# Transformer block: banded attention, multiscale pooling, memory cross-attention, 256 tokens

A Trainium2 kernel in Tile, and a series of changes to it. Each change is traced through the code, then its result is given.

The kernel walks one list of 648 weight subs; step `i` runs `firsts[i]`, splits the weights of sub `i + 3` into high and low F32R parts, queues a load, runs `tasks[i]`, and then issues the matmuls of sub `i`. Every weight product is accumulated in PSUM as high×high, high×low and low×high terms, while Scalar and Vector empty the banks and GpSimd computes the inverse square roots. PSUM banks are handed out by the Python list `free_banks` through `bank` and `done`. SBUF tiles share slots by tag (`uw`, `d`, `v`, `m0` to `m5`, `A0`, `A1`, `Y` and others), and Tile gives a slot to a tile at its first write and orders reads and writes with semaphores. The step numbers passed to `at` and `first_at` therefore decide which tile of a tag is written first and whether its predecessor has been read by then.

## The reference

~~~python
import jax, jax.numpy as jnp
from jax import lax
import numpy as np
D_MODEL = 4096
BATCH = 1
SEQ = 256
DEPTH = 1
CHUNK = 64
N_LEFT_CHUNKS = 8
BAND = N_LEFT_CHUNKS + 1
A_WIDTH = D_MODEL // 2
A_HEAD_DIM = 128
A_HEADS = A_WIDTH // A_HEAD_DIM
REL_MAX = 128
REL_SIZE = REL_MAX + CHUNK
B_WIDTH = D_MODEL - A_WIDTH
POOL_WINDOWS = (2, 4, 8, 16)
B_GROUPS = len(POOL_WINDOWS)
B_GROUP_DIM = B_WIDTH // B_GROUPS
MIX_WIDTH = A_WIDTH + B_WIDTH
IN_COLS = 4 * A_WIDTH + 2 * B_WIDTH
XA_HEADS = 4
XA_HEAD_DIM = D_MODEL // 16
XA_WIDTH = XA_HEADS * XA_HEAD_DIM
N_MEM = 256
EPS = 1e-6
NEG_INF = -1e30
kernel_name = "hybrid_chunked_attn_multiscale_pool_block"
def rmsnorm(x, g):
    xf = x.astype(jnp.float32)
    y = xf * lax.rsqrt(jnp.mean(xf * xf, axis=-1, keepdims=True) + EPS)
    return (y * g.astype(jnp.float32)).astype(x.dtype)
def chunked_rel_attention(q, k, v, rel_bias):
    b, s, h, dh = q.shape
    nc = s // CHUNK
    qc = (q * (dh ** -0.5)).reshape(b, nc, CHUNK, h, dh)
    pad = ((0, 0), (N_LEFT_CHUNKS * CHUNK, 0), (0, 0), (0, 0))
    kp = jnp.pad(k, pad).reshape(b, nc + N_LEFT_CHUNKS, CHUNK, h, dh)
    vp = jnp.pad(v, pad).reshape(b, nc + N_LEFT_CHUNKS, CHUNK, h, dh)
    band_idx = jnp.arange(nc)[:, None] + jnp.arange(BAND)[None, :]
    kb = kp[:, band_idx].reshape(b, nc, BAND * CHUNK, h, dh)
    vb = vp[:, band_idx].reshape(b, nc, BAND * CHUNK, h, dh)
    scores = jnp.einsum('bcqhd,bckhd->bchqk', qc, kb).astype(jnp.float32)
    qi = jnp.arange(CHUNK)[:, None]
    kj = jnp.arange(BAND * CHUNK)[None, :]
    dist = qi + N_LEFT_CHUNKS * CHUNK - kj
    rel_idx = jnp.clip(dist, -(CHUNK - 1), REL_MAX) + (CHUNK - 1)
    bias = rel_bias[:, rel_idx].astype(jnp.float32)
    key_chunk = jnp.arange(nc)[:, None] + jnp.repeat(jnp.arange(BAND), CHUNK)[None, :] - N_LEFT_CHUNKS
    valid = (key_chunk >= 0)[None, :, None, None, :]
    scores = jnp.where(valid, scores + bias[None, None], NEG_INF)
    probs = jax.nn.softmax(scores, axis=-1).astype(v.dtype)
    out = jnp.einsum('bchqk,bckhd->bcqhd', probs, vb)
    return out.reshape(b, s, h * dh)
def multiscale_pool(u, w_pool, pool_scale):
    b, s, c = u.shape
    uf = u.astype(jnp.float32)
    cs = jnp.pad(jnp.cumsum(uf, axis=1), ((0, 0), (1, 0), (0, 0)))
    t = jnp.arange(s)
    groups = []
    for gi, w in enumerate(POOL_WINDOWS):
        lo, hi = gi * B_GROUP_DIM, (gi + 1) * B_GROUP_DIM
        start = jnp.maximum(t + 1 - w, 0)
        count = (t + 1 - start).astype(jnp.float32)
        mean = (cs[:, 1:, lo:hi] - cs[:, start, lo:hi]) / count[None, :, None]
        groups.append(mean - uf[:, :, lo:hi])
    d = jnp.stack(groups, axis=2).astype(u.dtype)
    y = jnp.einsum('bsgi,gio->bsgo', d, w_pool).reshape(b, s, c)
    return y * pool_scale
def mixer_sublayer(x, g_pre, w_in, rel_bias, w_pool, pool_scale, w_out, g_post):
    b, s, _ = x.shape
    h = rmsnorm(x, g_pre)
    proj = h @ w_in
    q, k, v, gate_a, u_b, gate_b = jnp.split(
        proj, [A_WIDTH, 2 * A_WIDTH, 3 * A_WIDTH, 4 * A_WIDTH, 4 * A_WIDTH + B_WIDTH], axis=-1)
    shp = (b, s, A_HEADS, A_HEAD_DIM)
    att = chunked_rel_attention(q.reshape(shp), k.reshape(shp), v.reshape(shp), rel_bias)
    y_a = att * jax.nn.silu(gate_a)
    y_b = multiscale_pool(u_b, w_pool, pool_scale) * jax.nn.silu(gate_b)
    y = jnp.concatenate([y_a, y_b], axis=-1) @ w_out
    return x + rmsnorm(y, g_post)
def memory_xattn_sublayer(x, m, g_pre, w_xq, w_xk, w_xv, w_xo, g_post):
    b, s, _ = x.shape
    h = rmsnorm(x, g_pre)
    q = (h @ w_xq).reshape(b, s, XA_HEADS, XA_HEAD_DIM) * (XA_HEAD_DIM ** -0.5)
    k = (m @ w_xk).reshape(b, m.shape[1], XA_HEADS, XA_HEAD_DIM)
    v = (m @ w_xv).reshape(b, m.shape[1], XA_HEADS, XA_HEAD_DIM)
    scores = jnp.einsum('bshd,bmhd->bhsm', q, k).astype(jnp.float32)
    probs = jax.nn.softmax(scores, axis=-1).astype(v.dtype)
    out = jnp.einsum('bhsm,bmhd->bshd', probs, v).reshape(b, s, XA_WIDTH)
    return x + rmsnorm(out @ w_xo, g_post)
def setup_inputs(seed: int = 0) -> dict:
    key = jax.random.key(seed)
    ks = jax.random.split(key, 18)
    f32 = jnp.float32
    def nrm(k, shape, scale):
        return jax.random.normal(k, shape, f32) * scale
    def gain(k, shape):
        return 1.0 + 0.05 * jax.random.normal(k, shape, f32)
    return {
        "x": nrm(ks[0], (BATCH, SEQ, D_MODEL), 1.0),
        "mem": nrm(ks[1], (BATCH, N_MEM, D_MODEL), 1.0),
        "g_mix_pre": gain(ks[2], (DEPTH, D_MODEL)),
        "w_in": nrm(ks[3], (DEPTH, D_MODEL, IN_COLS), D_MODEL ** -0.5),
        "rel_bias": nrm(ks[4], (DEPTH, A_HEADS, REL_SIZE), 0.5),
        "w_pool": nrm(ks[5], (DEPTH, B_GROUPS, B_GROUP_DIM, B_GROUP_DIM), B_GROUP_DIM ** -0.5),
        "pool_scale": gain(ks[6], (DEPTH, B_WIDTH)),
        "w_out": nrm(ks[7], (DEPTH, MIX_WIDTH, D_MODEL), MIX_WIDTH ** -0.5),
        "g_mix_post": gain(ks[8], (DEPTH, D_MODEL)),
        "g_xa_pre": gain(ks[9], (DEPTH, D_MODEL)),
        "g_mem": gain(ks[10], (DEPTH, D_MODEL)),
        "w_xq": nrm(ks[11], (DEPTH, D_MODEL, XA_WIDTH), D_MODEL ** -0.5),
        "w_xk": nrm(ks[12], (DEPTH, D_MODEL, XA_WIDTH), D_MODEL ** -0.5),
        "w_xv": nrm(ks[13], (DEPTH, D_MODEL, XA_WIDTH), D_MODEL ** -0.5),
        "w_xo": nrm(ks[14], (DEPTH, XA_WIDTH, D_MODEL), XA_WIDTH ** -0.5),
        "g_xa_post": gain(ks[15], (DEPTH, D_MODEL)),
    }
def reference(x, mem, g_mix_pre, w_in, rel_bias, w_pool, pool_scale, w_out, g_mix_post,
              g_xa_pre, g_mem, w_xq, w_xk, w_xv, w_xo, g_xa_post):
    for layer in range(DEPTH):
        x = mixer_sublayer(x, g_mix_pre[layer], w_in[layer], rel_bias[layer], w_pool[layer],
                           pool_scale[layer], w_out[layer], g_mix_post[layer])
        m = rmsnorm(mem, g_mem[layer])
        x = memory_xattn_sublayer(x, m, g_xa_pre[layer], w_xq[layer], w_xk[layer], w_xv[layer],
                                  w_xo[layer], g_xa_post[layer])
    return x
_drawn_inputs = setup_inputs
def setup_inputs(seed=0):
    import zlib
    import numpy as np
    out = dict(_drawn_inputs(seed))
    spreads = {}
    factors = {}
    for name, (base, spread) in spreads.items():
        noise = np.random.default_rng([zlib.crc32(name.encode()), seed]).standard_normal(out[name].shape)
        drawn = base * np.exp(spread * noise) if base else spread * noise
        out[name] = __import__('jax').numpy.asarray(drawn.astype(out[name].dtype))
    for name, factor in factors.items():
        out[name] = (out[name] * factor).astype(out[name].dtype)
    return out
~~~

## The kernel

This version passes the check below.

~~~python
from contextlib import ExitStack
import numpy as np
import concourse.bass as bass
import concourse.tile as tile
from concourse import mybir
from concourse._compat import with_exitstack
from concourse.masks import make_identity
F32 = mybir.dt.float32
F32R = mybir.dt.float32r
AF = mybir.ActivationFunctionType
OP = mybir.AluOpType
AX = mybir.AxisListType
P = 128
S = 256
D = 4096
KT = D // P
NH = 16
HD = 128
XH = 4
XHD = 256
CHUNK = 64
REL_MAX = 128
EPS = 1e-6
SUB = 1024
WINDOWS = (2, 4, 8, 16)
NEG_INF = -1e30
G_MIX_PRE, G_MIX_POST, G_XA_PRE, G_MEM, G_XA_POST = 0, 32, 64, 96, 128
POOL_SCALE = 160
INV_COUNT = 176
NVEC = INV_COUNT + 4 * 16
XV_REST = 24
XO_HEAD = 6
OUT_HEAD = 4
def stream_order():
    def cols(kind, c):
        return [[(kind, c, 8 * s + i) for i in range(8)] for s in range(KT // 8)]
    def strip(kind, g, k):
        return [(kind, g, k), (kind, g, k + 1)]
    def pool(g):
        return [[("pool", g, c + j, i) for j in range(2) for i in range(4)] for c in (0, 2)]
    subs = []
    for hg in range(4):
        subs += [strip("v", hg, k) for k in range(0, KT, 2)]
        for h in range(4 * hg, 4 * hg + 4):
            for c in (h, 16 + h, 48 + h):
                subs += cols("in", c)
    xv = [strip("xv", 0, k) for k in range(0, KT, 2)]
    for g in range(4):
        for j, c in enumerate([64 + 4 * g + j for j in range(4)] + [80 + 4 * g + j for j in range(4)]):
            subs += cols("in", c)
            if j % 2 if g else j == 7:
                subs.append(xv.pop(0))
        if g < 3:
            subs += pool(g)
    subs += xv
    for k in range(0, KT, 8):
        if k == 16:
            subs += pool(3)
        subs += [[("out", c, k + i) for i in range(8)] for c in range(OUT_HEAD)]
    for c in range(OUT_HEAD, KT):
        subs += cols("out", c)
    for k in range(0, KT, 2):
        subs += [[("xk", k)], [("xk", k + 1)]]
        if k < XV_REST:
            subs += [strip("xv", 1, k)]
    for c in range(8):
        subs += cols("xq", c)
    subs += [strip("xv", 1, k) for k in range(XV_REST, KT, 2)]
    for k in (0, 4):
        for c in range(0, XO_HEAD, 2):
            subs += [[("xo", c + j, k + i) for j in range(2) for i in range(4)]]
    for c in range(XO_HEAD, KT):
        subs += [[("xo", c, i) for i in range(8)]]
    return subs
@with_exitstack
def block_kernel(ctx: ExitStack, tc: tile.TileContext, x, mem, ws, relb, vecs, out):
    nc = tc.nc
    subs = stream_order()
    n = len(subs)
    LA = 3
    WB = LA + 1
    RAWB = 4
    XB = 3
    MB = 6
    const = ctx.enter_context(tc.tile_pool(name="const", bufs=1))
    big = ctx.enter_context(tc.tile_pool(name="big", bufs=1))
    wpool = ctx.enter_context(tc.tile_pool(name="wpool", bufs=1))
    xin = ctx.enter_context(tc.tile_pool(name="xin", bufs=XB))
    com = ctx.enter_context(tc.tile_pool(name="com", bufs=1))
    psum = ctx.enter_context(tc.tile_pool(name="psum", bufs=1, space=bass.MemoryType.PSUM))
    ctx.enter_context(tc.manual_schedule())
    free_banks = [f"b{j}" for j in range(8)]
    owner = {}
    def bank(name):
        tag = free_banks.pop(0)
        t = psum.tile([P, 512], F32, tag=tag, name=name)
        owner[id(t)] = (tag, t)
        return t
    def done(t):
        free_banks.append(owner.pop(id(t))[0])
    def buf(tag, shape, name, dtype=F32, bufs=1):
        return com.tile(shape, dtype, tag=tag, name=name, bufs=bufs)
    tasks, firsts = {}, {}
    def at(i, f, *a):
        tasks.setdefault(i, []).append((f, a))
    def first_at(i, f, *a):
        firsts.setdefault(i, []).append((f, a))
    def halves(name):
        t = [big.tile([P, 16, 512], F32R, tag=f"A{j}", name=f"{name}{j}") for j in range(2)]
        def part(kt, k=1):
            return t[kt // 16][:, kt % 16:kt % 16 + k, :]
        return part
    def pairs(ap):
        return ap.rearrange("p (a b) -> p a b", b=S)
    raws, Hs, Ls = {}, {}, {}
    def load_sub(s, cuts=1):
        if s < n:
            raws[s] = wpool.tile([P, SUB], F32, tag="raw", name="raw", bufs=RAWB)
            w = SUB // cuts
            for j in range(cuts):
                nc.sync.dma_start(raws[s][:, j * w:j * w + w], ws[s][:, j * w:j * w + w])
    def split_sub(s, cuts=1):
        if s >= n:
            return
        r = raws.pop(s)
        h = wpool.tile([P, SUB], F32R, tag="wh", name="wh", bufs=WB)
        l = wpool.tile([P, SUB], F32R, tag="wl", name="wl", bufs=WB)
        w = SUB // cuts
        for j in range(cuts):
            c = slice(j * w, j * w + w)
            nc.scalar.copy(h[:, c], r[:, c])
            nc.vector.tensor_sub(l[:, c], r[:, c], h[:, c].bitcast(F32))
        Hs[s], Ls[s] = h, l
    def load_x(src, c, store, tag, eng=None):
        store[c] = xin.tile([P, 2, S], F32, tag=tag, name=tag, bufs=XB)
        (eng or nc.sync).dma_start(store[c], src[c])
    def split_act(dst, src, g):
        nc.scalar.activation(dst[:, :S], src, AF.Copy, scale=g)
        nc.vector.scalar_tensor_tensor(dst[:, S:], src, g, dst[:, :S].bitcast(F32), op0=OP.mult, op1=OP.subtract)
    class Rms:
        def __init__(self, name):
            self.name = name
            self.acc = None
        def square(self, src):
            if self.acc is None:
                self.acc = buf("acc", [P, 2, S], f"acc_{self.name}")
                nc.scalar.activation(self.acc, src, AF.Square)
                self.sq = None
            else:
                self.sq = buf("sq", [P, 2, S], "sq", bufs=2)
                nc.scalar.activation(self.sq, src, AF.Square)
        def add(self):
            if self.sq is not None:
                nc.vector.tensor_add(self.acc, self.acc, self.sq)
                self.sq = None
        def sums(self, src=None, first=True, last=True):
            if first:
                self.p = bank("ms")
            src = self.acc if src is None else src
            for t in range(2):
                for j in range(2):
                    nc.tensor.matmul(self.p[:, t:t + 1], src[:, j, t * P:(t + 1) * P], ones[:, 0:1],
                                     start=first and t + j == 0, stop=last and j == 1, skip_group_check=True)
        def root(self):
            v = const.tile([P, 2], F32, name=f"v_{self.name}")
            nc.vector.tensor_scalar(v, self.p[:, 0:2], 1.0 / D, EPS, op0=OP.mult, op1=OP.add)
            done(self.p)
            self.r = const.tile([P, 2], F32, name=f"r_{self.name}")
            nc.gpsimd.tensor_tensor(out=self.r, in0=v, in1=half, op=OP.pow)
            self.dg = buf("dg", [P, 2, P], "dg")
            for t in range(2):
                nc.vector.tensor_scalar(self.dg[:, t, :], ident, self.r[:, t:t + 1], None, op0=OP.mult)
        def spread(self):
            self.q = bank("mr")
            nc.tensor.matmul(self.q[:, :S], ones, self.dg.rearrange("p a b -> p (a b)"), start=True, stop=True)
        def keep(self):
            self.R = buf("R", [P, S], f"R_{self.name}", bufs=2)
            nc.scalar.copy(self.R, self.q[:, :S])
            done(self.q)
        def all_at(self, i):
            at(i, self.sums)
            first_at(i + 1, self.root)
            at(i + 2, self.spread)
            first_at(i + 3, self.keep)
    def mm_cols(acc, H, L, kk, X, first, last):
        w = slice(kk * P, kk * P + P)
        nc.tensor.matmul(acc, H[:, w], X, start=first, stop=last, skip_group_check=True)
        nc.tensor.matmul(acc[:, :S], L[:, w], X[:, :S], start=False, stop=last, skip_group_check=True)
    def mm_strip(accs, H, L, kk, X, first, last):
        w = slice(kk * 512, kk * 512 + 512)
        for t in range(2):
            xh = X[:, t * P:(t + 1) * P]
            xl = X[:, S + t * P:S + (t + 1) * P]
            nc.tensor.matmul(accs[t], xh, H[:, w], start=first, stop=False)
            nc.tensor.matmul(accs[t], xl, H[:, w], start=False, stop=False)
            nc.tensor.matmul(accs[t], xh, L[:, w], start=False, stop=last)
    def mm_xk(accs, H, L, X, first, last):
        for j in range(8):
            o = accs[j // 2][:, (j % 2) * S:(j % 2) * S + S]
            w = slice(j * P, j * P + P)
            nc.tensor.matmul(o, H[:, w], X[:, :S], start=first and j % 2 == 0, stop=False, skip_group_check=True)
            nc.tensor.matmul(o, H[:, w], X[:, S:], start=False, stop=False, skip_group_check=True)
            nc.tensor.matmul(o, L[:, w], X[:, :S], start=False, stop=last, skip_group_check=True)
    def gather(acc, dst):
        t = buf("t1", [P, S], "t1", bufs=2)
        nc.scalar.copy(t, acc[:, S:])
        nc.vector.tensor_add(dst, acc[:, :S], t)
        done(acc)
    accs = {}
    where = {}
    for i, s in enumerate(subs):
        for t in s:
            where.setdefault(t[:-1], {})[t[-1]] = i
    def begin(*key):
        return min(where[key].values())
    def end(*key):
        return max(where[key].values())
    xch = {}
    rx = Rms("x")
    def x_prep(c):
        for j in range(2):
            kt = 2 * c + j
            split_act(xHL(kt)[:, 0, :], xch[c][:, j, :], gv[:, G_MIX_PRE + kt:G_MIX_PRE + kt + 1])
    def x_stat(c):
        rx.square(xch.pop(c))
        rx.add()
    rx.all_at(KT // 2 - LA + 2)
    hd = {}
    def head_v(hg):
        v = buf("v", [P, 2, 512], "v")
        a = accs.pop(("v", hg))
        for t in range(2):
            nc.scalar.activation(v[:, t, :], a[t], AF.Copy, scale=rx.r[:, t:t + 1])
            done(a[t])
        hd["v", hg] = v
    def scaled(key, dst, R):
        s = buf("t2", [P, S], "t2")
        gather(accs.pop(key), s)
        nc.vector.tensor_mul(dst, s, R.R)
    def head_qk(h, j):
        if j == 0:
            hd["qk", h] = buf("m0", [P, 2, S], "qk")
        scaled(("in", 16 * j + h), hd["qk", h][:, j, :], rx)
    def head_bias(h):
        hd["b", h] = buf("m1", [P, 512], "rb")[:, :384]
        nc.sync.dma_start(hd["b", h], relb[h])
    def head_scores(h):
        p = bank("sc")
        qk = hd.pop(("qk", h))
        nc.tensor.matmul(p[:, 0:P], qk[:, 0, 0:P], qk[:, 1, 0:P], start=True, stop=True)
        nc.tensor.matmul(p[:, P:384], qk[:, 0, P:S], qk[:, 1, :], start=True, stop=True)
        hd["s", h] = p
    parts = (slice(0, P), slice(P, 384))
    def head_max(h):
        e, p = buf("m2", [P, 512], "pr")[:, :384], hd.pop(("s", h))
        nc.vector.scalar_tensor_tensor(e, p[:, :384], HD ** -0.5, hd.pop(("b", h)), op0=OP.mult, op1=OP.add)
        done(p)
        st = buf("st", [P, 8], "st", bufs=2)
        for t, c in enumerate(parts):
            nc.vector.reduce_max(st[:, t:t + 1], e[:, c], axis=AX.X)
        nc.vector.tensor_scalar(st[:, 2:4], st[:, 0:2], -1.0, None, op0=OP.mult)
        hd["p", h] = e, st
    def head_exp(h):
        e, st = hd["p", h]
        for t, c in enumerate(parts):
            nc.scalar.activation(e[:, c], e[:, c], AF.Exp, bias=st[:, 2 + t:3 + t], accum_out=st[:, 4 + t:5 + t])
    def head_soft(h):
        e, st = hd.pop(("p", h))
        nc.vector.reciprocal(st[:, 6:8], st[:, 4:6])
        for t, c in enumerate(parts):
            nc.vector.tensor_scalar(e[:, c], e[:, c], st[:, 6 + t:7 + t], None, op0=OP.mult)
        hd["p", h] = e
    def head_turn(h):
        p, e = bank("pt"), hd.pop(("p", h))
        for j in range(3):
            nc.tensor.transpose(p[:, j * P:(j + 1) * P], e[:, j * P:(j + 1) * P], ident)
        hd["pt", h] = p
    def head_turned(h):
        t, p = buf("m3", [P, 512], "ptc")[:, :384], hd.pop(("pt", h))
        nc.scalar.copy(t, p[:, :384])
        done(p)
        hd["pt", h] = t
    def head_att(h):
        p, v, t = bank("at"), hd["v", h // 4], hd.pop(("pt", h))
        c = slice((h % 4) * P, (h % 4) * P + P)
        nc.tensor.matmul(p[:, :S], v[:, 0, c], t[:, 0:S], start=True, stop=False, skip_group_check=True)
        nc.tensor.matmul(p[:, P:S], v[:, 1, c], t[:, S:384], start=False, stop=True, skip_group_check=True)
        hd["at", h] = p
    ge = {}
    def silu_in(key):
        ge[key] = buf("ge", [P, 2, S], "ge")
        scaled(key, ge[key][:, 0, :], rx)
    def silu_exp(key):
        t = ge[key]
        nc.scalar.activation(t[:, 1, :], t[:, 0, :], AF.Exp, scale=-1.0)
    def silu(key, dst, scale=None):
        t = ge.pop(key)
        g, e = t[:, 0, :], t[:, 1, :]
        nc.vector.tensor_scalar(e, e, 1.0, None, op0=OP.add)
        nc.vector.reciprocal(e, e)
        if scale is None:
            nc.vector.tensor_mul(dst, g, e)
        else:
            nc.vector.scalar_tensor_tensor(dst, g, scale, e, op0=OP.mult, op1=OP.mult)
    def head_gate(h):
        hd["g", h] = buf("m5", [P, 512], "sg")[:, :S]
        silu(("in", 48 + h), hd["g", h])
    def head_y(h):
        p = hd.pop(("at", h))
        nc.vector.tensor_mul(yT["y"][:, h, :], p[:, :S], hd.pop(("g", h)))
        done(p)
    for hg in range(4):
        at(end("v", hg) + 1, head_v, hg)
    for h in range(NH):
        eq, ek, eg = (end("in", c) for c in (h, 16 + h, 48 + h))
        at(eq + 1, head_bias, h)
        at(eq + 1, head_qk, h, 0)
        at(ek + 1, head_qk, h, 1)
        at(ek + 3, head_scores, h)
        at(ek + 4, head_max, h)
        at(eg + 1, silu_in, ("in", 48 + h))
        at(ek + 6, head_exp, h)
        at(eg + 2, silu_exp, ("in", 48 + h))
        at(ek + 7, head_soft, h)
        at(eg + 4, head_gate, h)
        at(ek + 9, head_turn, h)
        at(ek + 10, head_turned, h)
        at(ek + 12, head_att, h)
        at(ek + 13, head_y, h)
    pg = {}
    def pool_u(g, c):
        if "uw" not in pg:
            pg["uw"] = buf("uw", [P, 8, S + 16], "uw")
            nc.vector.memset(pg["uw"][:, :, 0:16], 0.0)
        scaled(("in", 64 + 4 * g + c), pg["uw"][:, c, 16:], rx)
    def pool_sum(g, b, j):
        step, o = 1 << j, 4 + 2 * (1 - j % 2)
        src = pg["uw"][:, o:o + 2, :] if j else pg["uw"][:, 2 * b:2 * b + 2, :]
        o = 4 + 2 * (j % 2)
        nc.vector.tensor_add(pg["uw"][:, o:o + 2, 16:], src[:, :, 16:], src[:, :, 16 - step:S + 16 - step])
    def pool_d(g, b):
        if b == 0:
            pg["d", g] = buf("d", [P, 4, 512], "d", dtype=F32R)
        u = pg["uw"][:, 2 * b:2 * b + 2, :]
        o = 4 + 2 * (g % 2)
        w = pg["uw"][:, o:o + 2, :]
        f = buf("f", [P, 2, 16], "f")
        ic = gv[:, INV_COUNT + 16 * g:INV_COUNT + 16 * g + 16][:, None, :].to_broadcast([P, 2, 16])
        nc.vector.tensor_mul(f, w[:, :, 16:32], ic)
        d = w[:, :, 16:]
        nc.vector.scalar_tensor_tensor(d, d, 1.0 / WINDOWS[g], u[:, :, 16:], op0=OP.mult, op1=OP.subtract)
        nc.vector.tensor_sub(d[:, :, 0:16], f, u[:, :, 16:32])
    def pool_split(g, b):
        o = 4 + 2 * (g % 2)
        d = pg["uw"][:, o:o + 2, 16:]
        hl = pg["d", g][:, 2 * b:2 * b + 2, :]
        nc.scalar.copy(hl[:, :, :S], d)
        nc.vector.tensor_sub(hl[:, :, S:], d, hl[:, :, :S].bitcast(F32))
    def pool_gate(g, c):
        if c == 0:
            pg["g", g] = buf("v", [P, 4, S], "pg")
        k = POOL_SCALE + 4 * g + c
        silu(("in", 80 + 4 * g + c), pg["g", g][:, c, :], gv[:, k:k + 1])
    def pool_y(g, c):
        s = buf("t2", [P, S], "t2")
        gather(accs.pop(("pool", g, c)), s)
        nc.vector.tensor_mul(yT["y"][:, 16 + 4 * g + c, :], s, pg["g", g][:, c, :])
    for g in range(4):
        for c in range(4):
            at(end("in", 64 + 4 * g + c) + 1, pool_u, g, c)
            at(end("in", 80 + 4 * g + c) + 1, silu_in, ("in", 80 + 4 * g + c))
            at(end("in", 80 + 4 * g + c) + 2, silu_exp, ("in", 80 + 4 * g + c))
            at(end("in", 80 + 4 * g + c) + (10 if g == 3 and c == 3 else 3), pool_gate, g, c)
            at(end("pool", g, c) + 1, pool_y, g, c)
        for b in range(2):
            e = end("in", 64 + 4 * g + 3)
            slots = [e + k for k in ((2, 3, 4, 6, 8), (10, 11, 12, 14, 15))[b]]
            for j in range(g + 1):
                at(slots[j], pool_sum, g, b, j)
            at(slots[g + 1], pool_d, g, b)
            at(slots[g + 1] + 1, pool_split, g, b)
    mch, mHL = {}, {}
    rm = Rms("m")
    count = [0]
    def m_prep(kt, stat):
        mHL[kt] = buf(f"m{count[0] % MB}", [P, 512], "mhl", dtype=F32R)
        count[0] += 1
        split_act(mHL[kt], mch[kt // 2][:, kt % 2, :], gv[:, G_MEM + kt:G_MEM + kt + 1])
        if kt % 2:
            c = mch.pop(kt // 2)
            if stat:
                rm.square(c)
    def m_pass(slots, stat=False):
        for kt, i, j in slots:
            if kt % 2 == 0:
                at(j, load_x, mem, kt // 2, mch, "min")
            at(i, m_prep, kt, stat)
            if stat and kt % 2:
                at(i + 1, rm.add)
    lead = {k: 2 if k >= KT - 2 else 3 if k >= KT - 4 else 4 for k in range(KT)}
    m_pass([(k, i - lead[k], i - lead[k] - 3) for k, i in sorted(where["xv", 0].items())], True)
    rm.all_at(end("xv", 0) + 3)
    m_pass([(k, i - 3, i - 6) for k, i in sorted(where["xk",].items())])
    m_pass([(k, i - 2, i - 4) for k, i in sorted(where["xv", 1].items()) if k >= XV_REST])
    kv = {}
    def xk_keep():
        kv["k"] = buf("d", [P, 8, S], "k")
        for j, a in enumerate(accs.pop(("xk",))):
            nc.vector.tensor_mul(kv["k"][:, 2 * j:2 * j + 2, :], pairs(a), rm.R[:, None, :].to_broadcast([P, 2, S]))
            done(a)
    def xv_keep(s):
        if s == 0:
            kv["v"] = buf("uw", [P, 8, S], "xv")
        for t, a in enumerate(accs.pop(("xv", s))):
            o = 4 * t + 2 * s
            nc.scalar.activation(kv["v"][:, o:o + 2, :], pairs(a), AF.Copy, scale=rm.r[:, t:t + 1])
            done(a)
    at(end("xk") + 1, xk_keep)
    for s in range(2):
        at(end("xv", s) + (1 if s else 4), xv_keep, s)
    yT = {}
    ry = Rms("y")
    def y_split(kt):
        if kt == 0:
            yT["hl"] = halves("yHL")
        dst, y = yT["hl"](kt, 2), yT["y"][:, kt:kt + 2, :]
        nc.scalar.copy(dst[:, :, :S], y)
        nc.vector.tensor_sub(dst[:, :, S:], y, dst[:, :, :S].bitcast(F32))
    for c in range(KT // 2):
        at(begin("out", 0) + (min(c - 3, -1) if c < 4 else c - 4 if c < 14 else c - 3), y_split, 2 * c)
    def out_keep(c):
        if c == 0:
            yT["x2"] = big.tile([P, KT, S], F32, tag="Y", name="x2")
        gather(accs.pop(("out", c)), yT["x2"][:, c, :])
    def out_sq(c):
        ry.square(yT["x2"][:, c:c + 2, :])
    def out_add(c):
        ry.add()
        for k in (c, c + 1):
            nc.vector.tensor_scalar(yT["x2"][:, k, :], yT["x2"][:, k, :], gv[:, G_MIX_POST + k:G_MIX_POST + k + 1],
                                    None, op0=OP.mult)
    for c in range(KT):
        at(end("out", c) + 1, out_keep, c)
        if c % 2:
            at(end("out", c) + 2, out_sq, c - 1)
            at(end("out", c) + 3, out_add, c - 1)
    e_out = end("out", KT - 1)
    ry.all_at(e_out + 5)
    x2c, h2 = {}, {}
    r2 = Rms("2")
    def x2_sum(c):
        if c == 0:
            h2["hl"] = halves("h2HL")
        t = yT["x2"][:, 2 * c:2 * c + 2, :]
        nc.vector.tensor_mul(t, t, ry.R[:, None, :].to_broadcast([P, 2, S]))
        nc.vector.tensor_add(t, t, x2c.pop(c))
    def x2_split(c):
        r2.square(yT["x2"][:, 2 * c:2 * c + 2, :])
        for kt in (2 * c, 2 * c + 1):
            split_act(h2["hl"](kt)[:, 0, :], yT["x2"][:, kt, :], gv[:, G_XA_PRE + kt:G_XA_PRE + kt + 1])
        r2.add()
    b = e_out + 8
    room = begin("xq", 0) - b
    for c in range(KT // 2):
        i = b + (c * room) // (KT // 2)
        at(i - 4, load_x, x, c, x2c, "xin")
        at(i, x2_sum, c)
        at(i + 1, x2_split, c)
    r2.all_at(begin("xq", 0) + 1)
    xa = {}
    def xq_keep(c):
        if c == 0:
            xa["qe"] = buf("v", [P, 2, 512], "qe")
        scaled(("xq", c), xa["qe"][:, 0, (c % 2) * S:(c % 2) * S + S], r2)
    sc = XHD ** -0.5
    def xa_scores(h):
        p, q, k = bank("xs"), pairs(xa["qe"][:, 0, :]), kv["k"]
        for i in range(2):
            for j in range(2):
                nc.tensor.matmul(p[:, i * S:(i + 1) * S], q[:, j, i * P:(i + 1) * P], k[:, 2 * h + j, :],
                                 start=j == 0, stop=j == 1)
        xa["s", h] = p
    def xa_max(h):
        xa["st"] = buf("st", [P, 8], "xst", bufs=2)
        nc.vector.reduce_max(xa["st"][:, 0:2], pairs(xa["s", h]), axis=AX.X)
        nc.vector.tensor_scalar(xa["st"][:, 2:4], xa["st"][:, 0:2], -sc, None, op0=OP.mult)
    def xa_exp(h):
        p, e, st = xa.pop(("s", h)), pairs(xa["qe"][:, 1, :]), xa["st"]
        for i in range(2):
            nc.scalar.activation(e[:, i, :], p[:, i * S:(i + 1) * S], AF.Exp, bias=st[:, 2 + i:3 + i], scale=sc,
                                 accum_out=st[:, 4 + i:5 + i])
        done(p)
        xa["e", h] = e, st
    def xa_soft(h):
        e, st = xa.pop(("e", h))
        nc.vector.reciprocal(st[:, 6:8], st[:, 4:6])
        for i in range(2):
            nc.vector.tensor_scalar(e[:, i, :], e[:, i, :], st[:, 6 + i:7 + i], None, op0=OP.mult)
        xa["p", h] = e
    def xa_turn(h):
        p, e = bank("xt"), xa.pop(("p", h))
        for j in range(2):
            for i in range(2):
                nc.tensor.transpose(p[:, j * S + i * P:j * S + (i + 1) * P], e[:, i, j * P:(j + 1) * P], ident)
        xa["pt", h] = p
    def xa_turned(h):
        t, p = buf(("ge", "xt")[h % 2], [P, 2, S], "xtc"), xa.pop(("pt", h))
        nc.scalar.copy(t, pairs(p))
        done(p)
        xa["pt", h] = t
    def xa_att(h):
        p, t = bank("xat"), xa.pop(("pt", h))
        for d in range(2):
            for j in range(2):
                v = kv["v"][:, 4 * j + h, d * P:(d + 1) * P]
                nc.tensor.matmul(p[:, d * S:(d + 1) * S], v, t[:, j, :], start=j == 0, stop=j == 1)
        xa["at", h] = p
    def xa_out(h):
        if h == 0:
            xa["o"] = big.tile([P, 8, 512], F32R, tag="A1", name="xoHL")
        a = xa.pop(("at", h))
        p, o = pairs(a), xa["o"][:, 2 * h:2 * h + 2, :]
        nc.scalar.copy(o[:, :, :S], p)
        nc.vector.tensor_sub(o[:, :, S:], p, o[:, :, :S].bitcast(F32))
        done(a)
    for c in range(8):
        at(end("xq", c) + (1 if c else 2), xq_keep, c)
    e = end("xq", 7)
    for h in range(XH):
        i = end("xq", 2 * h + 1)
        at(i + 2, xa_scores, h)
        first_at(i + 3, xa_max, h)
        at(i + 3, xa_exp, h)
        first_at(i + 4, xa_soft, h)
    for h in (0, 1):
        i = end("xq", 2 * h + 1)
        at(i + 5, xa_turn, h)
        first_at(i + 6, xa_turned, h)
        at(e + 1, xa_att, h)
        first_at(e + 2, xa_out, h)
    at(e + 1, xa_turn, 2)
    first_at(e + 2, xa_turned, 2)
    at(e + 5, xa_turn, 3)
    first_at(e + 6, xa_turned, 3)
    e = end("xv", 1)
    for h in (2, 3):
        at(e + 2, xa_att, h)
        first_at(e + 3, xa_out, h)
    rz = Rms("z")
    def xo_keep(c):
        if c == 0:
            yT["y2"] = big.tile([P, KT, S], F32, tag="A0", name="y2")
        gather(accs.pop(("xo", c)), yT["y2"][:, c, :])
    def xo_sq(c):
        rz.square(yT["y2"][:, c:c + 2, :])
    def xo_add(c):
        if c < KT - 2:
            rz.add()
        for k in (c, c + 1):
            nc.vector.tensor_scalar(yT["y2"][:, k, :], yT["y2"][:, k, :], gv[:, G_XA_POST + k:G_XA_POST + k + 1],
                                    None, op0=OP.mult)
    for c in range(KT):
        e = end("xo", c) + 1
        at(e, xo_keep, c)
        if c % 2 and c < KT - 1:
            at(e + 1, xo_sq, c - 1)
            first_at(e + 2, xo_add, c - 1)
    def finish():
        xo_sq(KT - 2)
        rz.sums(rz.sq, first=False)
        rz.root()
        rz.spread()
        xo_add(KT - 2)
        R = rz.q[:, :S][:, None, :]
        y, z = yT["y2"], yT["x2"]
        def scale(a, b):
            nc.vector.tensor_mul(y[:, a:b, :], y[:, a:b, :], R.to_broadcast([P, b - a, S]))
        def add(eng, a, b):
            eng.tensor_add(y[:, a:b, :], y[:, a:b, :], z[:, a:b, :])
            (nc.scalar if eng is nc.gpsimd else nc.sync).dma_start(out[:, a:b, :], y[:, a:b, :])
        v, g = nc.vector, nc.gpsimd
        plan = ((scale, 0, 2), (add, v, 0, 2), (scale, 2, 4), (scale, 4, 8), (add, g, 4, 8), (add, v, 2, 4),
                (scale, 8, 12), (scale, 12, 16), (add, g, 12, 16), (add, v, 8, 12), (scale, 16, 20),
                (scale, 20, 24), (add, g, 20, 24), (add, v, 16, 20), (scale, 24, 28), (add, g, 24, 26),
                (scale, 28, 32), (add, v, 26, 28), (add, v, 28, 30), (add, v, 30, 32))
        for f, *a in plan:
            f(*a)
        done(rz.q)
    at(n - 1, lambda: rz.sums(last=False))
    at(n, finish)
    def mm(i):
        H, L = Hs.pop(i), Ls.pop(i)
        for kk, t in enumerate(subs[i]):
            kind, key, kt = t[0], t[:-1], t[-1]
            first, last = kt == 0, kt == {"pool": 3, "xo": 7}.get(kind, KT - 1)
            if kind == "xk":
                if first:
                    accs[key] = [bank("xk") for _ in range(4)]
                mm_xk(accs[key], H, L, mHL[kt], first, last)
                continue
            strip = kind in ("v", "xv")
            if first:
                accs[key] = [bank("va"), bank("vb")] if strip else bank("acc")
            if kind == "xv":
                X = mHL[kt]
            elif kind in ("v", "in"):
                X = xHL(kt)[:, 0, :]
            elif kind == "pool":
                X = pg["d", key[1]][:, kt, :]
            elif kind == "out":
                X = yT["hl"](kt)[:, 0, :]
            elif kind == "xq":
                X = h2["hl"](kt)[:, 0, :]
            else:
                X = xa["o"][:, kt, :]
            (mm_strip if strip else mm_cols)(accs[key], H, L, kk, X, first, last)
    gv = const.tile([P, NVEC], F32, name="gv")
    nc.sync.dma_start(gv, vecs)
    load_x(x, 0, xch, "xin", nc.scalar)
    load_sub(0, 2)
    for s in range(1, RAWB):
        if s < XB:
            load_x(x, s, xch, "xin")
        load_sub(s)
    ident = const.tile([P, P], F32, name="ident")
    make_identity(nc, ident)
    ones = const.tile([P, P], F32, name="ones")
    nc.vector.memset(ones, 1.0)
    half = const.tile([P, 2], F32, name="half")
    nc.vector.memset(half, -0.5)
    nc.scalar.activation(const.tile([P, 2], F32, name="warm"), half, AF.Exp)
    w = bank("warm")
    for _ in range(10):
        nc.tensor.matmul(w[:, :P], ones, ones, start=True, stop=True)
    done(w)
    xHL = halves("xHL")
    yT["y"] = big.tile([P, KT, S], F32, tag="Y", name="y")
    for i in range(-LA, n + 1):
        s = i + LA
        for f, a in firsts.pop(i, []):
            f(*a)
        if s < KT // 2:
            x_prep(s)
        split_sub(s, 1 if s else 2)
        if s < KT // 2:
            x_stat(s)
            if s + XB < KT // 2:
                load_x(x, s + XB, xch, "xin")
        load_sub(s + RAWB)
        for f, a in tasks.pop(i, []):
            f(*a)
        if 0 <= i < n:
            mm(i)
    assert not tasks and not firsts, (sorted(tasks), sorted(firsts))
def weight_stream(w):
    def cols(a):
        return np.ascontiguousarray(a.reshape(a.shape[0] // P, P, -1))
    w_in, w_out, w_xo = cols(w["w_in"][0]), cols(w["w_out"][0]), cols(w["w_xo"][0])
    w_xq, w_xk, w_xv = cols(w["w_xq"][0]), cols(w["w_xk"][0]), cols(w["w_xv"][0])
    pool = [cols(w["w_pool"][0, g]) for g in range(4)]
    subs = stream_order()
    ws = np.empty((len(subs), P, SUB), np.float32)
    tiles = {"in": w_in, "out": w_out, "xq": w_xq, "xo": w_xo}
    for i, s in enumerate(subs):
        o = 0
        for t in s:
            kt = t[-1]
            if t[0] == "v":
                a = w_in[kt][:, 4096 + 512 * t[1]:4096 + 512 * t[1] + 512]
            elif t[0] == "xv":
                a = w_xv[kt][:, 512 * t[1]:512 * t[1] + 512]
            elif t[0] == "xk":
                a = w_xk[kt]
            elif t[0] == "pool":
                a = pool[t[1]][kt][:, P * t[2]:P * t[2] + P]
            else:
                a = tiles[t[0]][kt][:, P * t[1]:P * t[1] + P]
            ws[i, :, o:o + a.shape[1]] = a
            o += a.shape[1]
        assert o == SUB
    return ws
def bias_tiles(rel_bias):
    def tile_of(q0, nk):
        q, k = q0 + np.arange(P)[:, None], np.arange(nk)[None, :]
        b = rel_bias[0][:, np.clip(q - k, -(CHUNK - 1), REL_MAX) + CHUNK - 1]
        return np.where((k // CHUNK <= q // CHUNK)[None], b, np.float32(NEG_INF))
    return np.ascontiguousarray(np.concatenate([tile_of(0, P), tile_of(P, S)], axis=2).astype(np.float32))
def kernel(**inputs):
    import concourse.bacc as bacc
    from concourse.bass_utils import run_bass_kernel_spmd
    w = {k: np.asarray(v) for k, v in inputs.items()}
    def tokens(a):
        t = a[0].T.reshape(KT // 2, 2, P, S)
        return np.ascontiguousarray(t.transpose(0, 2, 1, 3))
    vecs = np.empty((P, NVEC), np.float32)
    for o, name in ((G_MIX_PRE, "g_mix_pre"), (G_MIX_POST, "g_mix_post"), (G_XA_PRE, "g_xa_pre"), (G_MEM, "g_mem"),
                    (G_XA_POST, "g_xa_post"), (POOL_SCALE, "pool_scale")):
        v = w[name][0].reshape(-1, P).T
        vecs[:, o:o + v.shape[1]] = v
    for g, win in enumerate(WINDOWS):
        vecs[:, INV_COUNT + 16 * g:INV_COUNT + 16 * g + 16] = 1.0 / np.minimum(np.arange(16) + 1, win)
    arrays = {
        "x_dram": tokens(w["x"]),
        "mem_dram": tokens(w["mem"]),
        "ws_dram": weight_stream(w),
        "relb_dram": bias_tiles(w["rel_bias"]),
        "vecs_dram": vecs,
    }
    nc = bacc.Bacc("TRN2", target_bir_lowering=False, num_devices=1)
    args = [nc.dram_tensor(k, a.shape, mybir.dt.from_np(a.dtype), kind="ExternalInput").ap() for k, a in arrays.items()]
    args.append(nc.dram_tensor("out_dram", (P, KT, S), F32, kind="ExternalOutput").ap())
    with tile.TileContext(nc) as tc:
        block_kernel(tc, *args)
    r = run_bass_kernel_spmd(nc, [arrays], core_ids=[0])
    o = r.results[0]["out_dram"]
    return np.ascontiguousarray(o.transpose(2, 1, 0).reshape(1, S, D))
~~~

## The check

Each version is built for the chip and then run in the instruction-level simulator with its race detector on. The run must end, and the outputs must be finite and agree with the reference within bounds. A version can fail by a data race (a PSUM bank conflict among them), a semaphore race, a deadlock, NaN or inf, wrong values, a read of memory that it has not written, or a refusal by the build. The simulator fills memory that was never written with NaN and refuses most reads of bytes that still belong to an earlier tile. Tile gives a tile its slot at its first write; tiles of one tag take their slots in the order in which the code first writes them, while other ready work may be reordered; a deadlock over slots is found when the kernel is built.

## Change 1, to the kernel above

~~~diff
--- before.py
+++ after.py
@@ -370,7 +370,7 @@
             at(end("in", 64 + 4 * g + c) + 1, pool_u, g, c)
             at(end("in", 80 + 4 * g + c) + 1, silu_in, ("in", 80 + 4 * g + c))
             at(end("in", 80 + 4 * g + c) + 2, silu_exp, ("in", 80 + 4 * g + c))
-            at(end("in", 80 + 4 * g + c) + (10 if g == 3 and c == 3 else 3), pool_gate, g, c)
+            at(end("in", 80 + 4 * g + c) + 3, pool_gate, g, c)
             at(end("pool", g, c) + 1, pool_y, g, c)
         for b in range(2):
             e = end("in", 64 + 4 * g + 3)
@@ -390,18 +390,17 @@
             c = mch.pop(kt // 2)
             if stat:
                 rm.square(c)
-    def m_pass(slots, stat=False):
-        for kt, i, j in slots:
+    def m_pass(slots, lead, ahead, stat=False):
+        for kt, i in slots:
             if kt % 2 == 0:
-                at(j, load_x, mem, kt // 2, mch, "min")
-            at(i, m_prep, kt, stat)
+                at(i - lead - ahead, load_x, mem, kt // 2, mch, "min")
+            at(i - lead, m_prep, kt, stat)
             if stat and kt % 2:
-                at(i + 1, rm.add)
-    lead = {k: 2 if k >= KT - 2 else 3 if k >= KT - 4 else 4 for k in range(KT)}
-    m_pass([(k, i - lead[k], i - lead[k] - 3) for k, i in sorted(where["xv", 0].items())], True)
-    rm.all_at(end("xv", 0) + 3)
-    m_pass([(k, i - 3, i - 6) for k, i in sorted(where["xk",].items())])
-    m_pass([(k, i - 2, i - 4) for k, i in sorted(where["xv", 1].items()) if k >= XV_REST])
+                at(i - lead + 1, rm.add)
+    m_pass(sorted(where["xv", 0].items()), 2, 3, True)
+    rm.all_at(end("xv", 0) + 1)
+    m_pass(sorted(where["xk",].items()), 3, 3)
+    m_pass([(k, i) for k, i in sorted(where["xv", 1].items()) if k >= XV_REST], 2, 2)
     kv = {}
     def xk_keep():
         kv["k"] = buf("d", [P, 8, S], "k")
@@ -417,7 +416,7 @@
             done(a)
     at(end("xk") + 1, xk_keep)
     for s in range(2):
-        at(end("xv", s) + (1 if s else 4), xv_keep, s)
+        at(end("xv", s) + (1 if s else 2), xv_keep, s)
     yT = {}
     ry = Rms("y")
     def y_split(kt):
@@ -629,10 +628,6 @@
     half = const.tile([P, 2], F32, name="half")
     nc.vector.memset(half, -0.5)
     nc.scalar.activation(const.tile([P, 2], F32, name="warm"), half, AF.Exp)
-    w = bank("warm")
-    for _ in range(10):
-        nc.tensor.matmul(w[:, :P], ones, ones, start=True, stop=True)
-    done(w)
     xHL = halves("xHL")
     yT["y"] = big.tile([P, KT, S], F32, tag="Y", name="y")
     for i in range(-LA, n + 1):
~~~

The change runs the last `pool_gate` earlier, gives each `m_pass` fixed leads, moves `rm.all_at` and `xv_keep(0)` two steps earlier, and drops the warm-up matmuls. Two things are to be checked: whether `rm.root` has produced `rm.r` before `xv_keep(0)` uses it, and whether each `m0`–`m5` and `min` buffer is read for the last time before its next tile is first written.

`xv` group 0 lies on subs 288, 299, up to 402, then 403, 404 and 405, so `end("xv", 0)` is 405. The last `rm.add` is on step 404 and `rm.sums` on 406. `rm.root` goes into `firsts[407]` and `xv_keep(0)` into `tasks[407]`. The loop empties `firsts.pop(i, [])` first, so the `OP.pow` writing `self.r` precedes its reader, which Tile makes wait.

The heads leave the `m` tags at step 264; the first prep is on 286. Six tags mean that tile k + 6 replaces tile k. In group 0, `mm(402)` reads tile 24 and tile 30 is written on 403. In the `xk` pass the closest pair is tile 22, read on 571, and tile 28, written on 573. In the last pass tile 24 is read on 612 and tile 30 written on 613.

`min` has three buffers. Load 15 on step 400 follows `m_prep(25)`, the last reader of chunk 12, in that step's list. In the later passes the reusing load comes at least one step after the reader, as with 611 after 610.

Verdict: it passes the check.

Result: the version passed the check.

## Change 2, on top of change 1

~~~diff
--- before.py
+++ after.py
@@ -30,32 +30,28 @@
 NVEC = INV_COUNT + 4 * 16
 XV_REST = 24
 XO_HEAD = 6
+XV_HEAD = 12
 OUT_HEAD = 4
 def stream_order():
     def cols(kind, c):
         return [[(kind, c, 8 * s + i) for i in range(8)] for s in range(KT // 8)]
     def strip(kind, g, k):
         return [(kind, g, k), (kind, g, k + 1)]
-    def pool(g):
-        return [[("pool", g, c + j, i) for j in range(2) for i in range(4)] for c in (0, 2)]
     subs = []
     for hg in range(4):
         subs += [strip("v", hg, k) for k in range(0, KT, 2)]
         for h in range(4 * hg, 4 * hg + 4):
             for c in (h, 16 + h, 48 + h):
                 subs += cols("in", c)
-    xv = [strip("xv", 0, k) for k in range(0, KT, 2)]
     for g in range(4):
-        for j, c in enumerate([64 + 4 * g + j for j in range(4)] + [80 + 4 * g + j for j in range(4)]):
+        for c in [64 + 4 * g + j for j in range(4)] + [80 + 4 * g + j for j in range(4)]:
             subs += cols("in", c)
-            if j % 2 if g else j == 7:
-                subs.append(xv.pop(0))
-        if g < 3:
-            subs += pool(g)
-    subs += xv
+        if g == 3:
+            subs += [strip("xv", 0, k) for k in range(0, XV_HEAD, 2)]
+        for c in (0, 2):
+            subs += [[("pool", g, c + j, i) for j in range(2) for i in range(4)]]
+    subs += [strip("xv", 0, k) for k in range(XV_HEAD, KT, 2)]
     for k in range(0, KT, 8):
-        if k == 16:
-            subs += pool(3)
         subs += [[("out", c, k + i) for i in range(8)] for c in range(OUT_HEAD)]
     for c in range(OUT_HEAD, KT):
         subs += cols("out", c)
@@ -381,42 +377,43 @@
             at(slots[g + 1] + 1, pool_split, g, b)
     mch, mHL = {}, {}
     rm = Rms("m")
+    b = begin("in", 0) + 8
+    for c in range(16):
+        at(b + 6 * c, load_x, mem, c, mch, "min")
+        at(b + 6 * c + 5, lambda c=c: rm.square(mch.pop(c)))
+        at(b + 6 * c + 6, rm.add)
+    rm.all_at(b + 6 * 15 + 8)
     count = [0]
-    def m_prep(kt, stat):
+    def m_prep(kt):
         mHL[kt] = buf(f"m{count[0] % MB}", [P, 512], "mhl", dtype=F32R)
         count[0] += 1
         split_act(mHL[kt], mch[kt // 2][:, kt % 2, :], gv[:, G_MEM + kt:G_MEM + kt + 1])
         if kt % 2:
-            c = mch.pop(kt // 2)
-            if stat:
-                rm.square(c)
-    def m_pass(slots, lead, ahead, stat=False):
+            del mch[kt // 2]
+    def m_pass(slots, lead, ahead):
         for kt, i in slots:
             if kt % 2 == 0:
                 at(i - lead - ahead, load_x, mem, kt // 2, mch, "min")
-            at(i - lead, m_prep, kt, stat)
-            if stat and kt % 2:
-                at(i - lead + 1, rm.add)
-    m_pass(sorted(where["xv", 0].items()), 2, 3, True)
-    rm.all_at(end("xv", 0) + 1)
+            at(i - lead, m_prep, kt)
+    m_pass(sorted(where["xv", 0].items()), 2, 3)
     m_pass(sorted(where["xk",].items()), 3, 3)
     m_pass([(k, i) for k, i in sorted(where["xv", 1].items()) if k >= XV_REST], 2, 2)
     kv = {}
     def xk_keep():
-        kv["k"] = buf("d", [P, 8, S], "k")
+        kv["k"] = buf("uw", [P, 8, S], "k")
         for j, a in enumerate(accs.pop(("xk",))):
             nc.vector.tensor_mul(kv["k"][:, 2 * j:2 * j + 2, :], pairs(a), rm.R[:, None, :].to_broadcast([P, 2, S]))
             done(a)
     def xv_keep(s):
         if s == 0:
-            kv["v"] = buf("uw", [P, 8, S], "xv")
+            kv["v"] = buf("d", [P, 8, S], "xv")
         for t, a in enumerate(accs.pop(("xv", s))):
             o = 4 * t + 2 * s
             nc.scalar.activation(kv["v"][:, o:o + 2, :], pairs(a), AF.Copy, scale=rm.r[:, t:t + 1])
             done(a)
     at(end("xk") + 1, xk_keep)
     for s in range(2):
-        at(end("xv", s) + (1 if s else 2), xv_keep, s)
+        at(end("xv", s) + 1, xv_keep, s)
     yT = {}
     ry = Rms("y")
     def y_split(kt):
@@ -425,8 +422,8 @@
         dst, y = yT["hl"](kt, 2), yT["y"][:, kt:kt + 2, :]
         nc.scalar.copy(dst[:, :, :S], y)
         nc.vector.tensor_sub(dst[:, :, S:], y, dst[:, :, :S].bitcast(F32))
-    for c in range(KT // 2):
-        at(begin("out", 0) + (min(c - 3, -1) if c < 4 else c - 4 if c < 14 else c - 3), y_split, 2 * c)
+    for kt in range(0, KT, 2):
+        at(begin("out", 0) - 5 + kt // 2, y_split, kt)
     def out_keep(c):
         if c == 0:
             yT["x2"] = big.tile([P, KT, S], F32, tag="Y", name="x2")
~~~

The change reorders the stream around `xv` and `pool(3)`, computes the `mem` statistics in an early separate pass, swaps the `k` and `xv` tags, and re-times `y_split`. Two things are to be checked: whether the last reads of `pg["d", 3]` precede the first write of `kv["v"]` in `d`, and whether `y_split` follows each `y` write and the last matmul on the `xHL` half it replaces.

The new stream puts `xv` group 0 on subs 390–395 and 398–407, with `pool(3)` between them on 396 and 397. `mm` reads `pg["d", 3]` only for those two pool subs. `xv_keep(0)` is on step 408 and writes `kv["v"]` under `d` there, eleven steps after the last read. `kv["k"]` takes `uw` on step 580; `pool_split(3, 1)`, the last reader of `pg["uw"]`, is on 389. The two `kv` tiles hold different tags and can live together.

`begin("out", 0)` is 408, so `y_split(kt)` runs on 403 + kt/2. Column 95, the last `in` column, occupies 386–389: its A0 part is read for the last time on 387 and its A1 part on 389. Tile gives slots at first write, so `yHL0` takes `A0` on 403 and `yHL1` takes `A1` on 411. The last `y` writes are `pool_y(3, 2)` and `pool_y(3, 3)` on 398, before every split. The `out` subs at 408, 412, 416 and 420 need pairs finished on 406, 410, 414 and 418.

Verdict: it passes the check.

Result: the version passed the check.

## Change 3, to the kernel above

~~~diff
--- before.py
+++ after.py
@@ -629,10 +629,6 @@
     half = const.tile([P, 2], F32, name="half")
     nc.vector.memset(half, -0.5)
     nc.scalar.activation(const.tile([P, 2], F32, name="warm"), half, AF.Exp)
-    w = bank("warm")
-    for _ in range(10):
-        nc.tensor.matmul(w[:, :P], ones, ones, start=True, stop=True)
-    done(w)
     xHL = halves("xHL")
     yT["y"] = big.tile([P, KT, S], F32, tag="Y", name="y")
     for i in range(-LA, n + 1):
~~~

The change removes the ten warm-up matmuls and the PSUM bank they took and returned. Two things are to be checked: whether every accumulation still clears its bank with `start=True` before any `start=False` matmul adds to it, and whether `free_banks`, now starting from `b0`, holds a free tag at every `bank` call.

`mm_cols` and `mm_strip` pass `start=first` on a 512-column matmul, which is a full bank. The score, attention, transpose and `spread` tiles each open with their own starting matmul or transpose. Two places rely on one start for several regions: `mm_xk` with `start=first and j % 2 == 0`, and `sums` with `start=first and t + j == 0`. The Trainium skill's page "PSUM — Partial Sum Buffer" states that a first matmul clears the written bits of the whole 2 KiB bank and that a later one overwrites where the bit is clear. The odd half in `mm_xk` and the second column in `sums` are thus overwritten, whatever the bank held. No sum depends on the removed matmuls.

`free_banks` starts with eight tags. Head steps hold at most three, the pool steps of groups 0 to 2 four and those of group 3 six. On step 408 `va`, `vb`, `ms` and three `out` accumulators make six. The peak is on 540 and 542: four `xk` banks, two `xv` banks and one bank of `ry`, seven in all. One tag is always left.

Verdict: it passes the check.

Result: the version passed the check.

## Change 4, on top of change 2

~~~diff
--- before.py
+++ after.py
@@ -413,7 +413,7 @@
             done(a)
     at(end("xk") + 1, xk_keep)
     for s in range(2):
-        at(end("xv", s) + 1, xv_keep, s)
+        at(end("xv", s) + (1 if s else 4), xv_keep, s)
     yT = {}
     ry = Rms("y")
     def y_split(kt):
~~~

The change moves `xv_keep(0)` from one to four steps after the last sub of `xv` group 0. Two things are to be checked: whether `free_banks` can serve the first `out` accumulators while the `va` and `vb` banks stay held, and whether `kv["v"]` takes `d` after the last read of `pg["d", 3]` and before `xa_att` reads it.

In this stream `end("xv", 0)` is 407 and `out` begins on 408, so `xv_keep(0)` now runs on step 411. Column 95's accumulator went back on 390 and the last pool accumulators on 398. The `rm` banks were used on steps 122–125. When `mm(408)` asks for a bank, only `va` and `vb` are out. The first three `out` columns raise the count to three, four and five on 408, 409 and 410. On 411 the tasks run before the matmuls, so `xv_keep(0)` returns two banks and the fourth column makes four. Eight tags cover this.

`pg["d", 3]` is read by the `pool(3)` subs 396 and 397 and by no later `mm`. `kv["v"]` is first written under `d` on 411, fourteen steps after. `xa_att(0)` and `xa_att(1)` read the columns of group 0 on 612. `xv_keep(1)` fills the other columns of the same tile on 616, and `xa_att(2)` and `xa_att(3)` read them on 617. `rm.r`, the scale, dates from step 123.

Verdict: it passes the check.

Result: the version passed the check.

## Change 5, on top of change 1

~~~diff
--- before.py
+++ after.py
@@ -403,7 +403,7 @@
     m_pass([(k, i) for k, i in sorted(where["xv", 1].items()) if k >= XV_REST], 2, 2)
     kv = {}
     def xk_keep():
-        kv["k"] = buf("d", [P, 8, S], "k")
+        kv["k"] = buf("uw", [P, 8, S], "k")
         for j, a in enumerate(accs.pop(("xk",))):
             nc.vector.tensor_mul(kv["k"][:, 2 * j:2 * j + 2, :], pairs(a), rm.R[:, None, :].to_broadcast([P, 2, S]))
             done(a)
~~~

The change places `kv["k"]` under the tag `uw` instead of `d`, leaving `kv["v"]` where it was. Two things are to be checked: whether the tile holding `uw` has had its last read before `xk_keep` first writes `kv["k"]`, and whether `xa_scores` and `xa_att` each read their own live tile from `kv`.

`uw` has `bufs=1`, and three tiles now ask for it. `pg["uw"]` is read for the last time by `pool_split(3, 1)` on step 399. `kv["v"]` is first written on 407 by `xv_keep(0)` and becomes the owner. `xk_keep` first writes `kv["k"]` under the same tag on 580. At that point `kv["v"]` still has `xa_att(0)` and `xa_att(1)` to come on 612, a second write by `xv_keep(1)` on 616, and `xa_att(2)` and `xa_att(3)` on 617. The single slot is not free.

`xa_att(h)` consumes `xa["pt", h]`, which comes from `xa_turn`, `xa_soft`, `xa_exp` and finally `xa_scores`, and `xa_scores` reads `kv["k"]`. So `kv["k"]` waits for `kv["v"]` to be released, and the release waits for readers that need `kv["k"]`: the circle is closed.

The stalled `tensor_mul` also holds the Vector queue, because `tc.manual_schedule()` keeps each engine's instructions in the order in which the code writes them. The `tensor_sub` of `split_sub(584)`, issued behind it, never reads its input; subs 584–587 keep all four `raw` slots, and `load_sub(588)` waits as well. The build finds a deadlock.

Verdict: it deadlocks.

Result: the version deadlocked.

~~~text
DeadlockException: Deadlock detected!
Tile k_14980 (needed by I-14981, InstTensorTensor from kernel.py::408) is waiting for a slot of tag 'uw' of pool 'com' (bufs=1); all of that tag's slots are held by xv_10379.
Tile raw_15006 (needed by I-15007, InstDMACopy from kernel.py::121) is waiting for a slot of tag 'raw' (without tag= or offset=, a tile's tag is its name) of pool 'wpool' (bufs=4); all of that tag's slots are held by raw_14879, raw_14911, raw_14948, raw_14978.
If the tiles on a line above must be live at the same time, raise bufs= for their tag or give some of them another tag.
  line 707, in kernel: with tile.TileContext(nc) as tc:
~~~

## Change 6, on top of change 3

~~~diff
--- before.py
+++ after.py
@@ -426,8 +426,8 @@
         dst, y = yT["hl"](kt, 2), yT["y"][:, kt:kt + 2, :]
         nc.scalar.copy(dst[:, :, :S], y)
         nc.vector.tensor_sub(dst[:, :, S:], y, dst[:, :, :S].bitcast(F32))
-    for c in range(KT // 2):
-        at(begin("out", 0) + (min(c - 3, -1) if c < 4 else c - 4 if c < 14 else c - 3), y_split, 2 * c)
+    for kt in range(0, KT, 2):
+        at(begin("out", 0) - 5 + kt // 2, y_split, kt)
     def out_keep(c):
         if c == 0:
             yT["x2"] = big.tile([P, KT, S], F32, tag="Y", name="x2")
~~~

The change schedules `y_split` one pair per step from five steps before the first `out` sub, replacing the piecewise offsets. Two things are to be checked: whether each half of `yHL` is first written after the last `in` matmul that reads the `xHL` half in `A0` or `A1`, and whether the `pool_y` writes for group 3 precede the `y_split` calls that read them.

`out` begins on sub 406, so `y_split(kt)` runs on 401 + kt/2. The last `in` column, 95, occupies subs 398–401: 398 and 399 read kt 0–15 of `xHL`, which is `A0`, and 400 and 401 read kt 16–31, which is `A1`. `halves("yHL")` names both tiles on 401, but a slot is given at the first write. `yHL0` is first written on 401, after `mm(399)`, and `yHL1` by `y_split(16)` on 409, after `mm(401)`.

`pool(3)` is on 414 and 415. `pool_y(3, 0)` and `pool_y(3, 1)` write `y` columns 28 and 29 on step 415, and `pool_y(3, 2)` and `pool_y(3, 3)` write columns 30 and 31 on 416. `y_split(28)` is also on 415 and `y_split(30)` on 416. Each step's list keeps the order of the `at` calls, and the pool loop is printed above the `y_split` loop, so the writer stands first both times. The `out` subs at 406, 410, 416 and 420 need pairs split by 404, 408, 412 and 416.

Verdict: it passes the check.

Result: the version passed the check.

## Change 7, on top of change 1

~~~diff
--- before.py
+++ after.py
@@ -370,7 +370,7 @@
             at(end("in", 64 + 4 * g + c) + 1, pool_u, g, c)
             at(end("in", 80 + 4 * g + c) + 1, silu_in, ("in", 80 + 4 * g + c))
             at(end("in", 80 + 4 * g + c) + 2, silu_exp, ("in", 80 + 4 * g + c))
-            at(end("in", 80 + 4 * g + c) + 3, pool_gate, g, c)
+            at(end("in", 80 + 4 * g + c) + (10 if g == 3 and c == 3 else 3), pool_gate, g, c)
             at(end("pool", g, c) + 1, pool_y, g, c)
         for b in range(2):
             e = end("in", 64 + 4 * g + 3)
~~~

The change delays the `pool_gate` of group 3, column 3 from three to ten steps after its `in` column ends. Two things are to be checked: whether that gate fills its part of `pg["g", 3]` before `pool_y(3, 3)` reads it, and whether its `ge` tile stays the owner of the slot until the delayed `silu` has read it.

Column 95 is the `in` column for group 3, column 3, on subs 398–401, so its `pool_gate` moves from step 404 to 411. `pool(3)` covers columns 0 and 1 on sub 414 and columns 2 and 3 on 415, which puts `pool_y(3, 3)` on 416. The gate writes `pg["g", 3][:, 3, :]` five steps earlier. That tile was first written under `v` by `pool_gate(3, 0)` on 391, and the next tile of `v` is `xa["qe"]`, first written by `xq_keep(0)` on 585. It is whole and live when `pool_y` reads it.

The `ge` tag has one buffer. Column 94's tile is written on 398 and read for the last time by its gate on 400. Column 95's tile is written by `silu_in` on 402, its second half by `silu_exp` on 403, and `silu` reads both on 411. No other `silu_in` follows column 95. The next tile of `ge` is the one of `xa_turned(0)` on step 593. The owner therefore stays in place through the delayed read.

Verdict: it passes the check.

Result: the version passed the check.
